# A change to a kernel

A Trainium2 kernel in raw Bass. Each change is traced through the code before it is run; then its result is given, and at the end why.

## The inputs

From the reference program:

~~~python
D_MODEL = 1024
BATCH = 1
SEQ = 256
DEPTH = 2
N_MIXERS = 2
ROPE_THETA = 500000.0
ROT_DIM = 16
Q_BLOCK = 128
NORM_EPS = 1e-6
NEG_INF = -1e30
DA_HEAD_DIM = 64
DA_V_DIM = 2 * DA_HEAD_DIM
DA_HEADS = D_MODEL // DA_V_DIM
NSA_HEAD_DIM = 64
NSA_HEADS = D_MODEL // NSA_HEAD_DIM
NSA_KV_GROUPS = 2
NSA_HEADS_PER_GROUP = NSA_HEADS // NSA_KV_GROUPS
NSA_CMP_BLOCK = 32
NSA_CMP_STRIDE = 16
NSA_CMP_HIDDEN = 4 * NSA_HEAD_DIM
NSA_SEL_BLOCK = 64
NSA_TOP_N = 16
NSA_WINDOW = 512
NSA_FORCE = 1e4
NSA_IN_DIM = NSA_HEADS * NSA_HEAD_DIM + 6 * NSA_KV_GROUPS * NSA_HEAD_DIM + 3 * NSA_HEADS
MOE_GROUPS = 4
MOE_EXPERTS_PER_GROUP = 8
MOE_EXPERTS = MOE_GROUPS * MOE_EXPERTS_PER_GROUP
MOE_TOP_K = 2
MOE_HIDDEN = D_MODEL // 4
N_MEM = 256
MLSTM_HEADS = 4
MLSTM_HEAD_DIM = D_MODEL // 16
MLSTM_WIDTH = MLSTM_HEADS * MLSTM_HEAD_DIM
MLSTM_CHUNK = 64
MLSTM_CONV = 4
CONF_CHANNELS = D_MODEL // 4
CONF_KERNEL = 31
FOX_HEADS = 8
FOX_HEAD_DIM = D_MODEL // 16
FOX_BLOCK = 128
def setup_inputs(seed=0):
    out = dict(first_inputs(seed))
    for name, value in second_inputs(seed + 1).items():
        if name != "x":
            out[name + "_2"] = value
    return out
def setup_inputs(seed=0):
    import zlib
    import numpy as np
    out = dict(_drawn_inputs(seed))
    spreads = {}
    factors = {'nsa_cmp_pos': 4.171,
     'nsa_cmp_b1': 8.0,
     'moe_b_group': 4.867,
     'moe_b_expert': 2.715,
     'mlstm_conv_b_2': 3.1,
     'mlstm_b_i_2': 64.0,
     'conf_ln_w_2': 3.873,
     'conf_ln_b_2': 2.941,
     'norm_xattn_w_2': 4.175,
     'norm_mem_w_2': 3.564,
     'norm_final_w_2': 8.416,
     'norm_ffn_w_2': 3.726}
    for name, (base, spread) in spreads.items():
        noise = np.random.default_rng([zlib.crc32(name.encode()), seed]).standard_normal(out[name].shape)
        drawn = base * np.exp(spread * noise) if base else spread * noise
        out[name] = __import__('jax').numpy.asarray(drawn.astype(out[name].dtype))
    for name, factor in factors.items():
        out[name] = (out[name] * factor).astype(out[name].dtype)
    return out
~~~

## The kernel

This version passes the check below. Parts that the changes do not touch are left out, as marked.

~~~python
import math
from contextlib import ExitStack
import numpy as np
import concourse.bass as bass
from concourse import mybir
P = 128
D = 1024
T = 256
KC = D // P
NTILE = 256
HID = 256
NEG = -1e30
# ... lines 13 to 24 left out
TAIL = 6
W2 = 17
FEW = 64
# ... lines 28 to 36 stand in the diff
ACT = mybir.ActivationFunctionType
AX = mybir.AxisListType
ROW_TILES = [
# ... lines 40 to 47 left out
for _t, _rows in enumerate(ROW_TILES):
    _at = 0
# ... lines 50 to 58 stand in the diff
    CAT[_name] = _at
    _at += _n
NCONST = _at
# ... lines 62 to 74 left out
TILE0, LIN0, OWNER = {}, {}, []
# ... lines 76 to 78 left out
    LIN0[_name] = len(OWNER)
# ... lines 80 to 102 left out
    return chunk_order(n).index((c, 1)) + 1
# ... lines 104 to 118 stand in the diff
UNITS = {"m0": 12, "m1": 12, "m2": 3 * M2}
# ... lines 120 to 140 left out
def emptied(who, lin):
    return sum(1 for w in OWNER[:lin + 1] if w == who)
def build(nc, t):
    ctx = ExitStack()
    with ctx:
# ... lines 146 to 148 left out
        def S(name):
            if name not in sems:
                sems[name] = ctx.enter_context(nc.semaphore(name))
            return sems[name]
        CON = sb("CON", [P, NCONST])
# ... lines 154 to 156 left out
        X = sb("X", [P, KC, T])
        H = sb("H", [P, KC, T])
        MEM = sb("MEM", [P, KC, T])
        BIG = sb("BIG", [P, 4 * KC, T])
        Q = BIG[:, 0:KC, :]
        K = BIG[:, KC:2 * KC, :]
        V = BIG[:, 2 * KC:3 * KC, :].rearrange("p (s c) t -> p s (c t)", s=2)
        O = BIG[:, 3 * KC:4 * KC, :]
        OTOK = O.rearrange("p (s c) t -> p s (c t)", s=2)
        YTOK = Q.rearrange("p (s c) t -> p s (c t)", s=2)
# ... lines 167 to 185 left out
        SQ = sb("SQ", [P, KC, T])
        ATT = sb("ATT", [P, 3, 2, 2, T])
        SM, PR, PN = (ATT[:, i] for i in range(3))
        PT = sb("PT", [P, 2, 2, T])
# ... lines 190 to 195 left out
        RS = sb("RS", [P, 2, T])
# ... lines 197 to 199 left out
        LAM = sb("LAM", [P, 16])
        LAMR = PN[:, 0, 0, :]
# ... lines 202 to 214 left out
        FIRST = sb("FIRST", [P, 4 * QMAX], I32)
        ITEMS = sb("ITEMS", [P, 2], I32)
# ... lines 217 to 228 left out
        PSB = [ctx.enter_context(nc.psum_tensor(f"B{i}", [P, 512], F32)) for i in range(8)]
# ... lines 230 to 236 stand in the diff
            a = CAT[name]
            return CON[0:rows, a:a + (n or dict(CONSTS)[name])]
        def col(name, i=0):
            return COLS[:, COL[name] + i:COL[name] + i + 1]
        ident = con("ident")
        def two(ap):
            return ap.rearrange("p (s t) -> p s t", s=2)
        def over2(ap):
            return ap.unsqueeze(1).to_broadcast([P, 2, T])
        causal = [con("causal")[:, 0:P], con("causal")[:, P:3 * P]]
# ... lines 247 to 292 left out
        ATTENDED = dict(STAGES)
        BEFORE, so_far = {}, (0, 0)
        for name, pairs in STAGES:
            BEFORE[name] = so_far
            so_far = (so_far[0] + len(pairs), so_far[1] + n_closed(pairs, len(pairs)))
        def outputs_of(tag, n):
            return BEFORE[tag][1] + n
# ... lines 300 to 312 left out
        NORMS = {"n0": (X, H, AG[:, 0, :], mods(0, 0)), "m0": (X, H, AG[:, 1, :], mods(0, 3)),
# ... lines 314 to 322 left out
        def nth(tag):
            return ORDER.index(tag) + 1
# ... lines 325 to 335 stand in the diff
            return (SLOT0[tag] + u) % RING
# ... lines 337 to 340 left out
            return S(f"f_in_{tag}{slot_of(tag, u)}"), (w * uses + (u // RING + 1)) * 16
# ... lines 342 to 348 stand in the diff
            sp.dma_start(BIG[:, 16:24, :].rearrange("p (s c) t -> p s (c t)", s=2),
                         t["x"].rearrange("(s p) d -> p s d", p=P)).then_inc(S("x_in"), 16)
            sp.dma_start(LAMR, t["lam"].to_broadcast([P, 256])).then_inc(S("small_in"), 16)
            sp.dma_start(SM[:, 0, 0, :].bitcast(I32), t["pos"].to_broadcast([P, T])).then_inc(S("small_in"), 16)
            def wait_free(holder):
                if holder is None:
                    return
                kind, n = holder
                if kind == "static":
                    sp.wait_ge(S("a_used"), n + 1)
            def load_unit(name, i, src):
# ... lines 360 to 363 left out
                sp.dma_start(W[:, slot, 0:width], src).then_inc(S(f"a_in{slot}"), 16)
# ... lines 365 to 378 left out
            def load_quads(tag, src):
# ... lines 380 to 389 left out
                sp.wait_ge(S(f"f_used_{tag}"), quads * 12)
            def load_wide(tag, src):
# ... lines 392 to 394 left out
                sp.wait_ge(S("plan"), NTH[tag] + 1)
                final = sp.value_load(ITEMS[0:1, 1:2], min_val=1 + TAIL, max_val=W2 - 1)
                with sp.Fori(0, final) as before:
                    first = sp.value_load(FIRST[0:1, bass.ds(before + 1, 1)], min_val=0, max_val=3 * M2 * (E2 - 1))
# ... lines 399 to 404 stand in the diff
                sp.dma_start(RB[:, :, :].rearrange("p a b -> p (a b)"),
                             t["route_b"].to_broadcast([P, 108])).then_inc(S("rest_in"), 16)
                sp.dma_start(PB[:, :], t["pre_b"]).then_inc(S("rest_in"), 16)
                sp.dma_start(W2D[:, :, :, :].rearrange("p a b c -> p (a b c)"), t["cmp_w2"]).then_inc(S("rest_in"), 16)
            for run in RUNS:
# ... lines 410 to 413 left out
                else:
                    for name in run:
# ... lines 416 to 418 left out
                        elif name.startswith("ada"):
                            for k in range(KC):
                                load_unit(name, k, t["ada"][KC * int(name[3:]) + k])
                            if name == "ada0":
# ... lines 423 to 432 stand in the diff
                return nc.tensor.matmul(out, lhsT, rhs, start=start, stop=stop, **kw)
            pe.wait_ge(S("con_in"), 16)
            pe.wait_ge(S("rows_in"), 64)
# ... lines 436 to 449 left out
            def ada_unit(i, k):
                slot, use = USE[AT[f"ada{i}", k]]
                pe.wait_ge(S(f"a_in{slot}"), 16 * use)
                if k == 0 and i >= 1:
                    pe.wait_ge(S("ada_copied"), i)
                for j in range(4):
                    last = mm(PSB[1][BLK * j:BLK * j + BLK, :], CACT[:, k, :], W[:, slot, 512 * j:512 * j + 512],
                              k == 0, k == KC - 1)
                last.then_inc(S("a_used"), 1)
            def ada_turn(i):
                pe.wait_ge(S("ada_copied"), i + 1)
                if i >= 1:
                    pe.wait_ge(S("mods"), i)
                for b in range(4):
                    last = nc.tensor.transpose(PSB[0][:, P * b:P * b + P], ADA_ROWS[i][:, P * b:P * b + P], ident)
                last.then_inc(S("ada_cols"), 1)
            def tile(name, i, src, tokens=False, nk=KC, fresh=None, halfway=None):
                (slot, use), q = USE[AT[name, i]], LIN0[name] + i
                pe.wait_ge(S(f"a_in{slot}"), 16 * use)
                if q >= 2:
                    pe.wait_ge(S(f"lin_{OWNER[q - 2]}"), emptied(OWNER[q - 2], q - 2))
# ... lines 471 to 479 stand in the diff
                            last = mm(o, src[:, k, s * P:s * P + P], w[:, k, :], k == 0, k == nk - 1)
# ... lines 481 to 485 left out
            def linear(name, src, tokens=False, nk=KC, fresh=None):
# ... lines 487 to 496 stand in the diff
                    last = mm(PSB[3][:, 0:T], con("mean_d"), SQ[:, k, :], k == 0, k == KC - 1)
                if i == 3:
                    last.then_inc(S("mean_sq"), 1)
            def norm(tag):
                for i in range(4):
                    mean_of(tag, i)
            def rope(tag, pairs, some):
                for r in some:
                    x, ready = pairs[r]
                    pe.wait_ge(S("lin_act"), ready)
                    if r >= 2:
                        pe.wait_ge(S(f"rope_use_{tag}"), r - 1)
                    mm(PSB[4 + r % 2][:, :], con("rope"), x.rearrange("p c t -> p (c t)"), True, True).then_inc(
                        S(f"rope_mm_{tag}"), 1)
            def steps(tag):
                pairs = ATTENDED[tag]
# ... lines 513 to 533 left out
                def turn(p):
# ... lines 535 to 538 left out
                    for u in x["turns"]:
                        bank = [PSB[6], PSB[2]][u]
                        for kt, kr in enumerate(x["rows"]):
                            for qt in range(2):
                                if full(x, kt, qt):
                                    last = nc.tensor.transpose(bank[0:kr, kt * T + qt * P:kt * T + qt * P + P],
                                                               a[:, u, qt, kt * P:kt * P + kr], ident)
                    last.then_inc(S("turned"), 1)
# ... lines 547 to 554 stand in the diff
                    for kt, kr in enumerate(x["rows"]):
# ... lines 556 to 562 left out
            def attend(tag):
# ... lines 564 to 571 stand in the diff
                        scores(p + 2)
                    for i, k in ada_units(tag, p):
# ... lines 574 to 592 stand in the diff
                    if r >= 1:
                        pe.wait_ge(S("group_rms"), 2 * (GROUPED[tag] + r) - 1)
                    mm(PSB[3][:, :], con(matrix), SQ[:, 2 * r:2 * r + 2, :].rearrange("p c t -> p (c t)"),
                       True, True).then_inc(S("group_mean"), 1)
            def route(tag, small):
                pe.wait_ge(S("rest_in"), 64)
                a, w = SAT[small]
                for k in range(KC):
                    pe.wait_ge(S("normed"), filled(tag) - KC + k + 1)
                    for s in range(2):
# ... lines 603 to 612 stand in the diff
                    for s in range(2):
                        for c in range(2):
# ... lines 615 to 621 stand in the diff
                mm(PSB[3][:, sets:2 * sets], con("ones"), m0, True, False)
# ... lines 623 to 629 stand in the diff
                def gather(w):
# ... lines 631 to 638 left out
                def quad(w):
# ... lines 640 to 672 left out
                    for r in range(4):
                        if r % 2 == 0:
                            pe.wait_ge(S(f"ytk_{tag}"), w * 2 + (r // 2 + 1))
                        if r >= 2:
                            pe.wait_ge(S(f"added_{tag}"), w * 4 + (r - 1))
                        for c in range(2):
                            k = 2 * r + c
# ... lines 680 to 686 stand in the diff
                with pe.Fori(1, quads) as w:
                    quad(w)
            def moe_wide(tag):
# ... lines 690 to 799 left out
                final = many + TAIL
# ... lines 801 to 803 left out
            def ffn(tag, n):
                base = AT[tag, (0, 0)]
                def gate_up(c):
# ... lines 807 to 810 left out
                        pe.wait_ge(S(f"up_{tag}"), c - 1)
# ... lines 812 to 817 stand in the diff
                    last.then_inc(S("a_used"), 2)
                def down(c):
# ... lines 820 to 822 left out
                    for k in range(KC):
                        for s in range(2):
                            a = 1024 * s + P * k
                            last = mm(PSB[4 + k // 2][:, (k % 2) * T:(k % 2) * T + T], W[:, slot, a:a + P],
# ... lines 827 to 833 stand in the diff
# ... lines 834 to 864 left out
            for k in range(KC):
                ada_unit(0, k)
            ada_turn(0)
# ... lines 868 to 889 stand in the diff
                tile("nsa_q", i, H)
# ... lines 891 to 901 left out
            for b in range(2):
                for kt in range(2):
# ... lines 904 to 912 stand in the diff
            pe.wait_ge(S("outputs"), outputs_of("a1", 8))
            linear("nsa_o", O)
# ... lines 915 to 917 left out
            for l in range(2):
# ... lines 919 to 921 left out
                for k in range(KC):
                    pe.wait_ge(S("normed"), filled(f"x{l}") - KC + k + 1)
# ... lines 924 to 993 left out
                pe.wait_ge(S("lin_act"), emptied("act", LIN0[f"x_q{l}"] + 1))
# ... lines 995 to 999 left out
                pe.wait_ge(S("outputs"), outputs_of(f"xt{l}", 4))
# ... lines 1001 to 1004 left out
# ... lines 1005 to 1013 stand in the diff
                                                   H[:, 2 * r + c, s * P:s * P + P], ident)
                last.then_inc(S("y_tr"), 1)
        @block.scalar
        def _(act):
            fn = nc.scalar.activation
            def lin(name, i, out, func=ACT.Copy):
                act.wait_ge(S("a_used"), AT[name, i] + 1)
                fn(out, two(PSB[(LIN0[name] + i) % 2][:, :]), func).then_inc(S("lin_act"), 1)
            def inverse_root(out, mean, name, count):
                fn(out, mean, ACT.Ln, bias=con("eps")).then_inc(S(name), 1)
                act.wait_ge(S(name), 2 * count - 1)
                fn(out, out, ACT.Exp, scale=-0.5).then_inc(S(name), 1)
            def norm_root(tag):
                act.wait_ge(S("mean_sq"), nth(tag))
# ... lines 1028 to 1031 left out
            def norm_shift(tag):
                _, dst, _, shift = NORMS[tag]
# ... lines 1034 to 1038 left out
            def norm(tag):
                norm_root(tag)
                norm_shift(tag)
# ... lines 1042 to 1046 left out
            def ada_copy(i):
                act.wait_ge(S("a_used"), AT[f"ada{i}", KC - 1] + 1)
                if i >= 1:
                    act.wait_ge(S("ada_cols"), i)
                fn(ADA_ROWS[i], PSB[1][:, :], ACT.Copy).then_inc(S("ada_copied"), 1)
            def steps(tag):
                pairs = ATTENDED[tag]
# ... lines 1054 to 1078 left out
                def outputs(p):
                    x = pairs[p]
                    if x["outs"]:
                        act.wait_ge(S("mixed"), p0 + p + 1)
                    for u, out in enumerate(x["outs"]):
                        fn(O[:, out, :], out_bank(pairs, p, u)[:, 0:T], ACT.Copy).then_inc(S("outputs"), 1)
                return exps, transposed, outputs
# ... lines 1086 to 1113 stand in the diff
                    if r >= 1:
                        act.wait_ge(S("group_done"), GROUPED[tag] + r)
                    inverse_root(RS[:, :, :], two(PSB[3][:, :]), "group_rms", GROUPED[tag] + r + 1)
# ... lines 1117 to 1122 left out
            def tokens(tag):
                for r in range(4):
                    act.wait_ge(S("htok_mm"), 4 * NTH[tag] + r + 1)
                    fn(HTOK[:, :, r * T:(r + 1) * T], two(PSB[4 + r][:, :]), ACT.Copy).then_inc(
                        S("htok"), 1)
            def moe_quads(tag):
                tokens(tag)
                def gathered(w):
# ... lines 1131 to 1134 left out
                def quad(w):
# ... lines 1136 to 1145 left out
                    for half in range(2):
# ... lines 1147 to 1154 stand in the diff
                with act.Fori(1, quads) as w:
                    quad(w)
            def moe_wide(tag):
# ... lines 1158 to 1160 left out
                def gathered(w):
# ... lines 1162 to 1205 left out
                final = many + TAIL
                put(final)
            def ffn(tag, n):
                base = AT[tag, (0, 0)]
                for c in range(n):
                    act.wait_ge(S("a_used"), base + after_up(n, c))
                    if c >= 2:
                        act.wait_ge(S(f"up_{tag}"), c - 1)
                    fn(A1[:, c % 2, :, :], two(PSB[2 * (c % 2)][:, :]), ACT.Silu).then_inc(S(f"silu_{tag}"), 1)
            act.wait_ge(S("con_in"), 16)
            act.wait_ge(S("cols_mm"), 1)
            for i in range(4):
                n = sum(k for _, k in ROW_TILES[i])
# ... lines 1219 to 1221 left out
            fn(CACT[:, :, :], cols8("c").unsqueeze(2).to_broadcast([P, KC, BLK]), ACT.Silu).then_inc(S("cact"), 1)
# ... lines 1223 to 1227 left out
            fn(SIN[:, :], SM[:, 1, 0, :], ACT.Sin).then_inc(S("tables"), 1)
            fn(COS[:, :], SM[:, 0, 0, :], ACT.Sin, scale=-1.0, bias=con("halfpi")).then_inc(S("tables"), 1)
            root_tables()
            act.wait_ge(S("lam_dot"), 1)
            fn(LAM[:, 2:4], LAM[:, 0:2], ACT.Exp).then_inc(S("lam_exp"), 1)
            ada_copy(0)
# ... lines 1234 to 1239 stand in the diff
            for i in range(4):
                lin("diff_k", i, K[:, 2 * i:2 * i + 2, :])
# ... lines 1242 to 1247 stand in the diff
            root_tables()
            norm("n1")
# ... lines 1250 to 1272 left out
            for l in range(2):
# ... lines 1274 to 1300 left out
                exps, transposed, outputs = steps(f"ml{l}")
# ... lines 1302 to 1365 left out
            def link(ins):
                pool_n[0] += 1
                ins.then_inc(S("pool_done"), 1)
                pool.wait_ge(S("pool_done"), pool_n[0])
# ... lines 1370 to 1392 left out
        def _(dve):
            done = [0]
            v = nc.vector
            def link(ins):
                done[0] += 1
                ins.then_inc(S("dve_done"), 1)
                dve.wait_ge(S("dve_done"), done[0])
            def squares_of(tag, i):
                src, c = NORMS[tag][0], 2 * i
                v.tensor_tensor(SQ[:, c:c + 2, :], src[:, c:c + 2, :], src[:, c:c + 2, :],
                                ALU.mult).then_inc(S("squares"), 1)
            def norm_squares(tag):
                for i in range(4):
                    if tag in ("n0", "mem"):
                        dve.wait_ge(S("x_cp"), i + 1 if tag == "n0" else i + 5)
                    squares_of(tag, i)
            def norm_apply(tag):
                src, dst, gain, shift = NORMS[tag]
                dve.wait_ge(S("rms"), 2 * nth(tag))
                for c in range(KC):
                    ins = v.scalar_tensor_tensor(out=(dst if shift is None else SQ)[:, c, :], in0=src[:, c, :],
                                                 scalar=gain[:, c:c + 1], in1=RS[:, 0, :],
                                                 op0=ALU.mult, op1=ALU.mult)
                    ins.then_inc(S("normed" if shift is None else "scaled"), 1)
                if shift is None:
                    dve.wait_ge(S("normed"), filled(tag))
            def norm(tag):
                norm_squares(tag)
                norm_apply(tag)
            def ada_take(i):
                dve.wait_ge(S("ada_cols"), i + 1)
                by_tile = lambda ap: ap.rearrange("p (j b) -> p j b", j=4)
                at = COL["ada_b"] + 16 * i
                ins = v.tensor_tensor(by_tile(MODS[:, 16 * i:16 * i + 16]),
                                      PSB[0][:, :].rearrange("p (b j r) -> p j b r", b=4, j=4)[:, :, :, 0],
                                      by_tile(COLS[:, at:at + 16]), ALU.add)
                ins.then_inc(S("mods"), 1)
                dve.wait_ge(S("mods"), i + 1)
                for part, gain in ((1, 0), (4, 1), (7, 2), (10, 3)):
                    if part // 2 == i:
                        link(v.scalar_tensor_tensor(out=AG[:, gain, :], in0=MODS[:, part * KC:part * KC + KC], scalar=1.0,
                                                    in1=cols8("norm_g", gain), op0=ALU.add, op1=ALU.mult))
# ... lines 1435 to 1485 left out
                            link(v.tensor_tensor(f, f, con("cmp_valid").unsqueeze(1).to_broadcast([P, 2, 2]), ALU.mult))
# ... lines 1487 to 1498 left out
            def attend(tag):
                pairs = ATTENDED[tag]
                front, back = steps(tag)
                def fronts(p):
                    for q in range(len(pairs)):
                        held = q - 1 if q and pairs[q - 1]["kind"] == "ml" else q - 2
                        if max(held, -1) == p:
# ... lines 1506 to 1528 stand in the diff
                if gate is None:
                    ins = v.tensor_tensor(X[:, 2 * i:2 * i + 2, :], two(bank[:, :]), X[:, 2 * i:2 * i + 2, :],
                                          ALU.add)
                else:
                    for s in range(2):
                        c = 2 * i + s
                        ins = v.scalar_tensor_tensor(out=X[:, c, :], in0=bank[:, s * T:s * T + T],
                                                     scalar=gate[:, c:c + 1], in1=X[:, c, :],
# ... lines 1537 to 1543 stand in the diff
                                    O[:, 2 * r:2 * r + 2, :], ALU.mult).then_inc(S("group_sq"), 1)
            def first_max(x, mx, n, hot, tmp, low):
# ... lines 1546 to 1551 left out
                link(v.tensor_tensor(hot[:, :, 0:n], tmp[:, :, 0:n],
                                     low.unsqueeze(2).to_broadcast([P, 2, n]), ALU.is_equal))
            def route(tag, k, w):
                v.memset(IPOS[:, :, :], -1.0)
                v.memset(IWT[:, :, :], 0.0)
                dve.wait_ge(S("rl"), NTH[tag] + 1)
                dve.wait_ge(S("rest_in"), 64)
                for s in range(2):
                    ins = v.tensor_tensor(LG[:, s, 0:w], LOGITS[s][:, 0:w], RB[:, k, 0:w], ALU.add)
                link(ins)
                ne = E2 if tag == "m2" else E1
# ... lines 1563 to 1640 left out
                    link(v.tensor_scalar(steps, con("iota")[:, 0:7], float(BLK), float(BLK), ALU.mult, ALU.add))
# ... lines 1642 to 1644 left out
                    link(v.tensor_tensor_scan(upto, own, con("zero")[:, 0:E1], 0.0, ALU.add, ALU.add))
                    link(v.tensor_tensor(before, upto, own, ALU.subtract))
                    link(v.tensor_tensor(sq[0], con("iota")[:, 0:XTRA].unsqueeze(2).to_broadcast([P, XTRA, E1]),
                                         by_item(before), ALU.subtract))
# ... lines 1649 to 1660 left out
                    link(v.tensor_tensor(sq[2], sq[1], by_item(con("iota")[:, 0:E1]), ALU.mult))
                    link(v.tensor_reduce(left[:, 0:XTRA], sq[2], AX.X, ALU.add))
                    v.tensor_scalar(FIRST[:, 0:E1], con("iota")[:, 0:E1], 3.0, None, ALU.mult)
                    v.tensor_scalar(FIRST[:, E1:E1 + XTRA], left[:, 0:XTRA], 3.0, None, ALU.mult)
                    link(v.tensor_scalar(steps[:, 0:4], con("iota")[:, 0:4], 4.0, None, ALU.mult))
# ... lines 1666 to 1693 left out
            def moe_wide(tag):
# ... lines 1695 to 1700 left out
                        ins = v.tensor_scalar(PICK[:, s, :], con("iota"), IPOS[:, s, at], None, ALU.is_equal)
# ... lines 1702 to 1732 left out
                        v.tensor_scalar(by_block(full), con("iota")[:, 0:3].unsqueeze(2).to_broadcast([P, 3, sets]),
                                        float(CAP), None, ALU.mult)
# ... lines 1735 to 1742 left out
                        link(v.tensor_tensor_scan(upto, big, con("zero")[:, 0:CANDS], 0.0, ALU.add, ALU.add))
                        link(v.tensor_tensor_scan(rest, small, con("zero")[:, 0:CANDS], 0.0, ALU.add, ALU.add))
# ... lines 1745 to 1773 left out
                        link(v.tensor_tensor(hot, con("iota")[:, 0:wmax].unsqueeze(2).to_broadcast([P, wmax, CANDS]),
                                             by_item(place), ALU.is_equal))
# ... lines 1776 to 1785 left out
                        link(v.tensor_copy(by_block(rest), each(con("iota")[:, 0:sets])))
# ... lines 1787 to 1843 left out
                    item(many + (p + 1), big, many + p, p == 0 or TAIL_BIG[p - 1])
# ... lines 1845 to 1851 stand in the diff
                    dve.wait_ge(S(f"silu_{tag}"), c + 1)
                    if c >= 2:
                        dve.wait_ge(S("a_used"), base + after_down(n, c - 2))
                    v.tensor_tensor(A2[:, c % 2, :, :], A1[:, c % 2, :, :], two(PSB[2 * (c % 2) + 1][:, :]),
# ... lines 1856 to 1864 stand in the diff
            norm_squares("n0")
            dve.wait_ge(S("small_in"), 32)
            link(v.tensor_copy(SM[:, 0, 1, :], SM[:, 0, 0, :].bitcast(I32)))
            link(v.tensor_scalar(SM[:, 1, 0, :], SM[:, 0, 1, :], con("invfreq"), None, ALU.mult))
# ... lines 1869 to 1877 left out
            v.tensor_scalar(SM[:, 1, 0, :], SM[:, 1, 0, :], 3.141592, -3.141592, ALU.min, ALU.max).then_inc(
# ... lines 1879 to 1892 left out
            v.tensor_scalar(LAM[:, 5:6], col("subln"), 1.0 - lam_init, None, ALU.mult)
# ... lines 1894 to 1899 stand in the diff
                v.tensor_tensor(MEM[:, c, :], MEM[:, c, :], RS[:, 1, :], ALU.mult).then_inc(S("normed"), 1)
            dve.wait_ge(S("normed"), filled("mem"))
# ... lines 1902 to 1920 stand in the diff
                for g in range(2):
# ... lines 1922 to 1927 left out
                v.tensor_copy(z[:, :, 30:32], COLS[:, COL["cmp_pos"] + 16 * kv:COL["cmp_pos"] + 16 * kv + 16]
                              .unsqueeze(2).to_broadcast([P, 16, 2])).then_inc(S("cmpz"), 1)
# ... lines 1930 to 1947 left out
# ... lines 1948 to 1954 stand in the diff
                dve.wait_ge(S("pre"), l + 1)
                dve.wait_ge(S("pre_zero"), 1)
                dve.wait_ge(S("rest_in"), 64)
                z = PRE[:, 1:3, :]
                for r, rows in enumerate((4, 4, 8)):
                    ins = v.tensor_scalar(PRE[0:rows, r, :], PRE[0:rows, r, :], PB[0:rows, 3 * l + r:3 * l + r + 1], None,
# ... lines 1961 to 1967 left out
                zero = con("zero", rows=8)
# ... lines 1969 to 2036 left out
# ... lines 2037 to 2043 stand in the diff
    c["ident"][i, i] = 1.0
# ... lines 2045 to 2085 left out
def lay_out(x):
# ... lines 2087 to 2091 left out
    rows = {"ada_b": r(x["ada_b"]), "c": r(x["c"]), "cmp_b1": r(x["nsa_cmp_b1"]), "subln": r(x["diff_subln_g"]),
# ... lines 2093 to 2150 left out
~~~

## The check

Each version is built for the chip and then run in the instruction-level simulator with its race detector on. The run must end, and the outputs must be finite and agree with the reference within bounds. A version can fail by a data race, a semaphore race, a deadlock, NaN or inf, wrong values, a read of memory that it has not written, or a refusal by the build. The simulator fills memory that was never written with NaN and refuses most reads of bytes that still belong to an earlier tile.

## Change 1, to the kernel above

~~~diff
--- before.py
+++ after.py
@@ -28,9 +28,7 @@
 CANDS = 3 * E2
 NFREE = 2048
 SETS_ADA = 2 * 6 * D // NFREE
-ADA_IN = {"a0": [(1, -2, 2), (1, -1, 4), (1, 0, 6), (1, 1, 8), (2, 3, 3), (2, 4, 6), (2, 5, 8)],
-          "a1": [(4, j - 2, j + 1) for j in range(8)] + [(5, j + 8, j + 1) for j in range(8)]}
-ADA_ROUTE = {"normed": (0, 3), "tokens": (3, 5), "counts": (5, 7), "gathered": (7, 8)}
+ADA_IN = {"a0": (4, {1: 0, 2: 2, 3: 4}), "a1": (1, {4: 0, 5: 9})}
 F32 = mybir.dt.float32
 I32 = mybir.dt.int32
 ALU = mybir.AluOpType
@@ -50,9 +48,10 @@
     for _name, _n in _rows:
         COL[_name] = _t * P + _at
         _at += _n
-CONSTS = [("ident", P), ("mean_d", P), ("mean_128", P), ("mean_64", P), ("mean_256", P),
-          ("rope", P), ("causal", 3 * P), ("zero", 2 * P), ("cmp_mask", 32), ("cmp_valid", 2),
-          ("iota", 96), ("tri", P), ("ones", P), ("invfreq", 1), ("eps", 1), ("halfpi", 1), ("sel", 8 * P)]
+CONSTS = [("ident", P), ("mean_d", P), ("invfreq", 1), ("eps", 1), ("halfpi", 1), ("mean_128", P), ("mean_64", P),
+          ("mean_256", P), ("rope", P), ("causal", 3 * P), ("zero", 2 * P), ("cmp_mask", 32), ("cmp_valid", 2),
+          ("iota", 96), ("tri", P), ("ones", P), ("sel", 8 * P)]
+NFIRST = 2 * P + 3
 CAT = {}
 _at = 0
 for _name, _n in CONSTS:
@@ -104,15 +103,12 @@
 def after_down(n, c):
     return chunk_order(n).index((c, 2)) + 1
 def ada_units(tag, j):
-    out, done = [], {}
-    for i, step, upto in ADA_IN.get(tag, []):
-        if step == j:
-            out += [(i, k) for k in range(done.get(i, 0), upto)]
-        done[i] = upto
-    return out
+    per, first = ADA_IN.get(tag, (1, {}))
+    return [(i, per * (j - j0) + r) for i, j0 in first.items() for r in range(per) if 0 <= j - j0 < KC // per]
 def ada_ended(tag, j):
-    return [i for i, step, upto in ADA_IN.get(tag, []) if step == j and upto == KC]
-RUNS = [("ada0", "diff_q", "diff_k", "diff_v", "ada1", "ada2", "diff_o", "ada3"), "m0",
+    per, first = ADA_IN.get(tag, (1, {}))
+    return [i for i, j0 in first.items() if j == j0 + KC // per - 1]
+RUNS = [("ada0", "diff_q", "diff_k", "diff_v", "ada1", "ada2", "ada3", "diff_o"), "m0",
         ("nsa_kv", "nsa_q", "cmp", "ada4", "ada5", "nsa_o"), "m1",
         ("mix_in0", "x_v0", "x_k0", "mix_o0", "x_q0", "x_o0", "d0", "mix_in1", "x_v1", "x_k1", "mix_o1", "x_q1",
          "x_o1"), "m2"]
@@ -230,7 +226,6 @@
         OBANK = [PSB[7], PSB[3]]
         LOGITS = [PSB[2], PSB[0]]
         MLMASK = [b[:, T:2 * T] for b in OBANK]
-        HEADSQ = [b[:, T:2 * T] for b in OBANK]
         TAIL_BIG = [False, True, False, True, False, False]
         LNMEAN, LNVAR = PSB[7][:, T:2 * T], PSB[3][:, T:2 * T]
         def con(name, n=None, rows=P):
@@ -325,11 +320,11 @@
         def filled(tag):
             return KC * (FILLED.index(tag) + 1)
         BEFORE_NORM = {"diff_o": "m0", "nsa_o": "m1", "mix_o0": "xa0", "x_o0": "d0", "mix_o1": "xa1", "x_o1": "m2"}
-        GROUPED = {"gm0": KC, "gm1": KC + 1}
+        GROUPED = {"g0": 0, "gm0": 4, "gm1": 5}
         def shifted(tag):
             return KC * sum(1 for n in ORDER[:nth(tag) - 1] if NORMS[n][3] is not None)
         SQF = SQ[:, :, :].rearrange("p c t -> p (c t)")
-        ADA_ROWS = [PT[:, 0, :, :].rearrange("p a t -> p (a t)") if i in (0, 3) else SQF[:, 0:512] for i in range(SETS_ADA)]
+        ADA_ROWS = [PT[:, 0, :, :].rearrange("p a t -> p (a t)")] + [SQF[:, 0:512]] * (SETS_ADA - 1)
         RAW = SQF[:, 0:4 * 260].rearrange("p (c t) -> p c t", c=4)
         CPAD = SQF[:, 1040:1040 + 2 * 286].rearrange("p (c t) -> p c t", c=2)
         def slot_of(tag, u):
@@ -342,7 +337,7 @@
         block = ctx.enter_context(nc.Block())
         @block.sync
         def _(sp):
-            sp.dma_start(CON[:, :], t["consts"]).then_inc(S("con_in"), 16)
+            sp.dma_start(CON[:, 0:NFIRST], t["consts"][:, 0:NFIRST]).then_inc(S("con_in"), 16)
             for i in range(4):
                 n = sum(k for _, k in ROW_TILES[i])
                 sp.dma_start(SQ[0:n, i, 0:P], t[f"rows{i}"]).then_inc(S("rows_in"), 16)
@@ -399,6 +394,7 @@
                     for u, (c, part) in enumerate(order):
                         load_item(tag, before + 1, u, src[bass.ds(first + (3 * c + part), 1)].rearrange("a p n -> p (a n)"))
             def load_rest():
+                sp.dma_start(CON[:, NFIRST:], t["consts"][:, NFIRST:]).then_inc(S("con_in"), 16)
                 sp.dma_start(BIG[:, 24:32, :].rearrange("p (s c) t -> p s (c t)", s=2),
                              t["mem"].rearrange("(s p) d -> p s d", p=P)).then_inc(S("mem_in"), 16)
                 sp.dma_start(SMW[:, :], t["small"]).then_inc(S("rest_in"), 16)
@@ -423,10 +419,11 @@
                                 load_rest()
                         else:
                             load_group(name)
-            sp.wait_ge(S("y_out"), 4)
-            sp.dma_start(t["out"].rearrange("(s p) d -> p s d", p=P),
-                         BIG[:, 0:8, :].rearrange("p (s c) t -> p s (c t)", s=2)).then_inc(S("out_done"), 16)
-            sp.wait_ge(S("out_done"), 16)
+            for r in range(4):
+                sp.wait_ge(S("y_out"), r + 1)
+                sp.dma_start(t["out"].rearrange("(s p) d -> p s d", p=P)[:, :, r * T:(r + 1) * T],
+                             YTOK[:, :, r * T:(r + 1) * T]).then_inc(S("out_done"), 16)
+            sp.wait_ge(S("out_done"), 64)
         @block.tensor
         def _(pe):
             def mm(out, lhsT, rhs, start, stop, **kw):
@@ -471,9 +468,7 @@
                 w = W[:, slot, 0:nk * NTILE].rearrange("p (k n) -> p k n", k=nk)
                 for s in range(2):
                     for k in range(nk):
-                        if fresh == "heads" and s == 0:
-                            pe.wait_ge(S("group_done"), k + 1)
-                        elif fresh and s == 0:
+                        if fresh and s == 0:
                             pe.wait_ge(S("normed"), filled(fresh) - KC + k + 1)
                         o = PSB[q % 2][:, s * T:s * T + T]
                         if tokens:
@@ -487,10 +482,16 @@
                 after = BEFORE_NORM.get(name)
                 for i in range(NTILES[name]):
                     tile(name, i, src, tokens, nk, fresh if i == 0 else None)
-                    if after and i:
-                        mean_of(after, i - 1)
+                    if after and i == 3:
+                        mean_along(after, 2)
                 if after:
-                    mean_of(after, 3)
+                    mean_along(after, 3)
+            def mean_along(tag, i):
+                pe.wait_ge(S("squares"), 4 * (nth(tag) - 1) + i + 1)
+                for k in ((0, 1) if i == 2 else (6, 7)):
+                    last = mm(PSB[3][:, 0:T], con("mean_d"), SQ[:, k, :], k == 0, k == 7)
+                if i == 3:
+                    last.then_inc(S("mean_sq"), 1)
             def mean_of(tag, i):
                 pe.wait_ge(S("squares"), 4 * (nth(tag) - 1) + i + 1)
                 for k in (2 * i, 2 * i + 1):
@@ -547,8 +548,6 @@
                 def mix(p):
                     x = pairs[p]
                     pe.wait_ge(S("turned_out"), p0 + p + 1)
-                    if tag == "a0" and p >= 2:
-                        pe.wait_ge(S("group_rms"), 2 * (p - 2) + 1)
                     before = (n_closed(pairs, p - 1) if p else 0) + max(1, len(x["outs"])) - 2
                     if x["first"] and before >= 1:
                         pe.wait_ge(S("outputs"), o0 + before)
@@ -564,8 +563,6 @@
                 scores, turn, mix = steps(tag)
                 n = len(ATTENDED[tag])
                 scores(0)
-                for i, k in ada_units(tag, -1):
-                    ada_unit(i, k)
                 scores(1)
                 for p in range(n):
                     if p + 2 < n:
@@ -574,19 +571,10 @@
                         ada_unit(i, k)
                     for i in ada_ended(tag, p - 2):
                         ada_turn(i)
-                    if tag == "a0" and p >= 2:
-                        head_mean(p - 2)
                     if p:
                         mix(p - 1)
                     turn(p)
-                if tag == "a0":
-                    head_mean(n - 2)
                 mix(n - 1)
-                if tag == "a0":
-                    head_mean(n - 1)
-            def head_mean(h):
-                pe.wait_ge(S("group_sq"), h + 1)
-                mm(HEADSQ[h % 2], con("mean_128"), SQ[:, 2 + h % 4, :], True, True).then_inc(S("group_mean"), 1)
             def group_mean(tag, matrix, n):
                 for r in range(n):
                     pe.wait_ge(S("group_sq"), GROUPED[tag] + r + 1)
@@ -603,10 +591,6 @@
                         last = mm(LOGITS[s][:, 0:w], H[:, k, s * P:s * P + P],
                                   SMW[:, a + k * w:a + k * w + w], k == 0, k == KC - 1)
                 last.then_inc(S("rl"), 1)
-            def ada_route(tag, point):
-                if tag == "m0":
-                    for k in range(*ADA_ROUTE[point]):
-                        ada_unit(3, k)
             def tokens_and_counts(tag):
                 sets = SETS[tag]
                 for r in range(4):
@@ -615,7 +599,6 @@
                             last = nc.tensor.transpose(PSB[4 + r][:, s * T + c * P:s * T + c * P + P],
                                                        H[:, 2 * r + c, s * P:s * P + P], ident)
                     last.then_inc(S("htok_mm"), 1)
-                ada_route(tag, "tokens")
                 pe.wait_ge(S("mask"), NTH[tag] + 1)
                 m0, m1 = MASK[:, 0, 0:sets], MASK[:, 1, 0:sets]
                 mm(PSB[3][:, 0:sets], con("tri"), m0, True, True)
@@ -623,7 +606,6 @@
                 mm(PSB[3][:, sets:2 * sets], con("tri"), m1, False, True)
                 mm(PSB[3][:, 2 * sets:3 * sets], con("ones"), m0, True, False)
                 mm(PSB[3][:, 2 * sets:3 * sets], con("ones"), m1, False, True).then_inc(S("count"), 1)
-                ada_route(tag, "counts")
                 pe.wait_ge(S("htok"), 4 * NTH[tag] + 4)
             def moe_quads(tag):
                 tokens_and_counts(tag)
@@ -680,7 +662,6 @@
                             last = mm(PSB[7 - r % 2][:, c * T:c * T + T], YTK4[:, k * P:k * P + P], PUT4, True, True)
                         last.then_inc(S(f"spread_{tag}"), 1)
                 gather(0)
-                ada_route(tag, "gathered")
                 quad(0)
                 pe.wait_ge(S("plan"), NTH[tag] + 1)
                 quads = pe.value_load(ITEMS[0:1, 0:1], min_val=QUADS, max_val=QMAX)
@@ -812,6 +793,8 @@
                     for half in range(2):
                         for s in range(2):
                             for k in range(KC):
+                                if c == 0 and half == 0 and s == 0:
+                                    pe.wait_ge(S("normed"), filled(tag) - KC + k + 1)
                                 a = 512 * (k % 4) + 256 * half + P * s
                                 last = mm(PSB[2 * (c % 2) + half][:, s * T:s * T + T],
                                           W[:, units[k // 4][0], a:a + P], H[:, k, :], k == 0, k == KC - 1)
@@ -827,7 +810,6 @@
                                       A2[:, c % 2, s, :], c == 0 and k % 2 == 0 and s == 0, False,
                                       skip_group_check=True)
                     last.then_inc(S("a_used"), 1)
-                pe.wait_ge(S("normed"), filled(tag))
                 gate_up(0)
                 for c in range(n):
                     if c + 1 < n:
@@ -868,22 +850,21 @@
             pe.wait_ge(S("mem_in"), 16)
             for r in range(4, 8):
                 turn_in(r)
+            pe.wait_ge(S("con_in"), 32)
             linear("diff_q", H, fresh="n0")
             norm("mem")
             linear("diff_k", H)
             for i in range(4):
                 tile("diff_v", i, H, tokens=True)
                 rope("r0", rope_pairs(0), (2 * i, 2 * i + 1))
+            pe.wait_ge(S("rope_use_r0"), 8)
             pe.wait_ge(S("lin_act"), emptied("act", LIN0["diff_v"] + 3))
-            for i, k in ada_units("a0", -2):
-                ada_unit(i, k)
-            pe.wait_ge(S("rope_use_r0"), 8)
             attend("a0")
-            linear("diff_o", O, fresh="heads")
-            ada_route("m0", "normed")
+            group_mean("g0", "mean_128", 4)
+            pe.wait_ge(S("group_done"), 4)
+            linear("diff_o", O)
             route("m0", "route0")
             moe_quads("m0")
-            ada_turn(3)
             norm("n1")
             linear("nsa_kv", H, fresh="n1")
             for i in range(4):
@@ -904,9 +885,6 @@
                     last = nc.tensor.transpose(PSB[7][:, (2 * b + kt) * P:(2 * b + kt) * P + P],
                                                K[:, 3 + 2 * b, kt * P:kt * P + P], ident)
             last.then_inc(S("kvt_mm"), 1)
-            pe.wait_ge(S("lin_act"), emptied("act", LIN0["nsa_q"] + 3))
-            for i, k in ada_units("a1", -2):
-                ada_unit(i, k)
             pe.wait_ge(S("cmp_kv"), 2)
             pe.wait_ge(S("kvt"), 1)
             attend("a1")
@@ -1005,9 +983,13 @@
                 else:
                     route(tag, "route2")
                     moe_wide(tag)
-            norm("y")
-            pe.wait_ge(S("normed"), filled("y"))
+            for j, i in enumerate((0, 2, 1, 3)):
+                pe.wait_ge(S("squares"), 4 * (nth("y") - 1) + j + 1)
+                for k in (2 * i, 2 * i + 1):
+                    last = mm(PSB[3][:, 0:T], con("mean_d"), SQ[:, k, :], k == 0, k == KC - 1)
+            last.then_inc(S("mean_sq"), 1)
             for r in range(4):
+                pe.wait_ge(S("normed"), filled("y") - KC + 2 * r + 2)
                 for s in range(2):
                     for c in range(2):
                         last = nc.tensor.transpose(PSB[4 + r][:, s * T + c * P:s * T + c * P + P],
@@ -1086,28 +1068,16 @@
             def attend(tag):
                 pairs = ATTENDED[tag]
                 exps, transposed, outputs = steps(tag)
-                n = len(pairs)
                 exps(0)
-                for p in range(n):
-                    if p + 1 < n:
+                for p in range(len(pairs)):
+                    if p + 1 < len(pairs):
                         exps(p + 1)
                     for i in ada_ended(tag, p):
                         ada_copy(i)
-                    if tag == "a0" and p >= 2:
-                        head_root(p - 2)
                     transposed(p)
                     if p:
                         outputs(p - 1)
-                if tag == "a0":
-                    head_root(n - 2)
-                outputs(n - 1)
-                if tag == "a0":
-                    head_root(n - 1)
-            def head_root(h):
-                act.wait_ge(S("group_mean"), h + 1)
-                if h >= 2:
-                    act.wait_ge(S("group_done"), h - 1)
-                inverse_root(RS[:, h % 2, :], HEADSQ[h % 2], "group_rms", h + 1)
+                outputs(len(pairs) - 1)
             def group_mean(tag, n):
                 for r in range(n):
                     act.wait_ge(S("group_mean"), GROUPED[tag] + r + 1)
@@ -1147,8 +1117,6 @@
                         fn(YTK4[:, 512 * half:512 * half + 512], PSB[4 + half][:, :], ACT.Copy).then_inc(
                             S(f"ytk_{tag}"), 1)
                 gathered(0)
-                if tag == "m0":
-                    ada_copy(3)
                 quad(0)
                 act.wait_ge(S("plan"), NTH[tag] + 1)
                 quads = act.value_load(ITEMS[0:1, 0:1], min_val=QUADS, max_val=QMAX)
@@ -1234,6 +1202,7 @@
             norm_shift("n0")
             for r in range(4, 8):
                 copy_in(r)
+            act.wait_ge(S("con_in"), 32)
             for i in range(4):
                 lin("diff_q", i, Q[:, 2 * i:2 * i + 2, :])
             norm_root("mem")
@@ -1242,6 +1211,7 @@
             for i in range(4):
                 lin("diff_v", i, V[:, :, i * NTILE:(i + 1) * NTILE])
             attend("a0")
+            group_mean("g0", 4)
             norm("m0")
             route("m0")
             moe_quads("m0")
@@ -1506,23 +1476,10 @@
                             front(q)
                 fronts(-1)
                 for p in range(len(pairs)):
-                    if tag == "a0" and p >= 2:
-                        head_square(p - 2)
-                    if tag == "a0" and p >= 3:
-                        head_scale(p - 3)
                     back(p)
                     fronts(p)
                     for i in ada_ended(tag, p - 2):
                         ada_take(i)
-            def head_square(h):
-                dve.wait_ge(S("outputs"), outputs_of("a0", h + 1))
-                if h >= 4:
-                    dve.wait_ge(S("group_mean"), h - 3)
-                v.tensor_tensor(SQ[:, 2 + h % 4, :], O[:, h, :], O[:, h, :], ALU.mult).then_inc(S("group_sq"), 1)
-            def head_scale(h):
-                dve.wait_ge(S("group_rms"), 2 * (h + 1))
-                v.scalar_tensor_tensor(out=O[:, h, :], in0=O[:, h, :], scalar=LAM[:, 5:6], in1=RS[:, h % 2, :],
-                                       op0=ALU.mult, op1=ALU.mult).then_inc(S("group_done"), 1)
             def residual(name, i, gate=None):
                 dve.wait_ge(S("a_used"), AT[name, i] + 1)
                 bank = PSB[(LIN0[name] + i) % 2]
@@ -1537,7 +1494,13 @@
                                                      op0=ALU.mult, op1=ALU.add)
                 ins.then_inc(S("lin_dve"), 1)
                 dve.wait_ge(S("lin_dve"), emptied("dve", LIN0[name] + i))
-                squares_of(BEFORE_NORM[name], i)
+                tag, c = BEFORE_NORM[name], 2 * i
+                if i in (0, 3):
+                    squares_of(tag, i)
+                else:
+                    link(v.tensor_tensor(SQ[:, c:c + 2, :], X[:, c:c + 2, :], X[:, c:c + 2, :], ALU.mult))
+                    dve.wait_ge(S("squares"), 4 * (nth(tag) - 1) + i)
+                    v.tensor_tensor(SQ[:, 0:2, :], SQ[:, 0:2, :], SQ[:, c:c + 2, :], ALU.add).then_inc(S("squares"), 1)
             def group_squares(tag, n):
                 for r in range(n):
                     v.tensor_tensor(SQ[:, 2 * r:2 * r + 2, :], O[:, 2 * r:2 * r + 2, :],
@@ -1845,7 +1808,9 @@
                 final = many + TAIL
                 for r in range(2):
                     added(final, r)
-                dve.wait_ge(S(f"added_{tag}"), final * 4 + 4)
+                    dve.wait_ge(S(f"added_{tag}"), final * 4 + (2 * r + 2))
+                    squares_of("y", r)
+                    squares_of("y", r + 2)
             def ffn(tag, n):
                 base = AT[tag, (0, 0)]
                 for c in range(n):
@@ -1856,9 +1821,9 @@
                                     ALU.mult).then_inc(S(f"up_{tag}"), 1)
                 dve.wait_ge(S("a_used"), base + after_down(n, n - 1))
                 for b in range(4):
-                    ins = v.tensor_tensor(X[:, 2 * b:2 * b + 2, :], two(PSB[4 + b][:, :]),
-                                          X[:, 2 * b:2 * b + 2, :], ALU.add)
-                link(ins)
+                    link(v.tensor_tensor(X[:, 2 * b:2 * b + 2, :], two(PSB[4 + b][:, :]),
+                                         X[:, 2 * b:2 * b + 2, :], ALU.add))
+                    squares_of("x1", b)
             dve.wait_ge(S("con_in"), 16)
             dve.wait_ge(S("rows_in"), 64)
             dve.wait_ge(S("cols_mm"), 1)
@@ -1894,6 +1859,7 @@
             ada_take(0)
             norm_apply("n0")
             dve.wait_ge(S("normed"), filled("n0"))
+            dve.wait_ge(S("con_in"), 32)
             norm_squares("mem")
             dve.wait_ge(S("rms"), 2 * nth("mem"))
             for c in range(KC):
@@ -1902,19 +1868,21 @@
             dve.wait_ge(S("tables"), 2)
             rope("r0", rope_pairs(0))
             attend("a0")
-            head_square(KC - 2)
-            head_scale(KC - 3)
-            head_square(KC - 1)
-            head_scale(KC - 2)
-            head_scale(KC - 1)
+            dve.wait_ge(S("outputs"), outputs_of("a0", 8))
+            group_squares("g0", 4)
+            for r in range(4):
+                dve.wait_ge(S("group_rms"), 2 * (r + 1))
+                for s in range(2):
+                    c = 2 * r + s
+                    ins = v.scalar_tensor_tensor(out=O[:, c, :], in0=O[:, c, :], scalar=LAM[:, 5:6],
+                                                 in1=RS[:, s, :], op0=ALU.mult, op1=ALU.mult)
+                ins.then_inc(S("group_done"), 1)
             for i in range(4):
                 residual("diff_o", i, mods(0, 2))
             norm_apply("m0")
             route("m0", 0, 36)
             moe_quads("m0", mods(0, 5))
-            norm_squares("n1")
-            ada_take(3)
-            norm_apply("n1")
+            norm("n1")
             dve.wait_ge(S("lin_act"), emptied("act", LIN0["nsa_kv"]))
             for kv in range(2):
                 z = CMPZ[:, kv].rearrange("p a t -> p (a t)").rearrange("p (m n) -> p m n", m=16)
@@ -1948,7 +1916,9 @@
             moe_quads("m1", mods(1, 5))
             norm("f1")
             for l in range(2):
-                norm(f"x{l}")
+                if l == 0:
+                    norm_squares("x0")
+                norm_apply(f"x{l}")
                 v.memset(RAW[:, :, 0:3], 0.0).then_inc(S("pads"), 1)
                 v.memset(CPAD[:, :, 0:30], 0.0).then_inc(S("pads"), 1)
                 dve.wait_ge(S("pads"), 2 * l + 2)
@@ -2037,7 +2007,7 @@
                 else:
                     route(tag, 2, E2)
                     moe_wide(tag)
-            norm("y")
+            norm_apply("y")
 def constants():
     c = {n: np.zeros((P, k), np.float32) for n, k in CONSTS}
     i = np.arange(P)
~~~

### Trace

1. The diff, in order.
 - ADA_IN, ada_units, ada_ended: which ada units run at which attend step. ADA_ROUTE goes.
 - CONSTS reordered, NFIRST = 2*128+3 = 259. RUNS puts ada3 before diff_o.
 - HEADSQ goes. GROUPED gets g0: 0, gm0: 4, gm1: 5. ADA_ROWS[3] moves from PT to SQF[0:512].
 - SP: CON in two DMAs on con_in; output in four DMAs on out_done.
 - PE: mean_along (SQ, PSB[3]), head_mean removed, group_mean g0, per-k normed waits in ffn, y mean order 0,2,1,3, con_in 32, two pre-attend ada blocks removed.
 - ACT: head_root removed, group_mean g0, con_in 32.
 - DVE: residual folds squares into SQ[0:2]; squares for y and x1 move earlier; g0 loop.

2. CON split. `ident`, `mean_d`, `invfreq`, `eps`, `halfpi` occupy 128+128+3 = 259 columns, equal to NFIRST. The ranges are disjoint. Early printed readers use ident (turns), mean_d (n0), invfreq, eps and halfpi. PE waits 32 before diff_q, ACT before lin diff_q, DVE before squares of mem. `rope`, `zero` and `tri` have later printed readers. Some early left-out lines cannot be checked.

3. Can `wait_ge(S("con_in"), 16)` be met by a mix of both DMAs? The Trainium skill's DMA page warns that two DMAs in flight on one semaphore can fill each other's count. load_rest follows eight load_unit calls of ada0. load_unit calls wait_free, whose static holder needs `a_used >= n + 1`. The ring size line is left out. A quad has 12 units, which is regular if RING divides 12. Twelve 8 KiB slots next to X, H, MEM (24 KiB), BIG 32, SQ 8, ATT 12, PT 4, CON 11, HTOK 8, A1/A2 and the rest would strain about 208 KiB, so 4 or 6 is the likely ring. With 6, ada0 unit 6 waits a_used 1, which PE raises only after `pe.wait_ge(S("con_in"), 16)`. The second CON DMA then starts after the first is complete. This closes if RING is below 8; it stays the main doubt.

4. Ada schedule in a0, 8 pairs. ada1: steps 0 and 1, four units each; ada2: 2 and 3; ada3: 4 and 5. Copies by ACT at p = 1, 3, 5; turns and takes at p = 3, 5, 7, all below 8. PE at p=2 needs ada_copied 2: ACT at p=1 has it. ACT ada_copy(2) at p=3 needs ada_cols 2, from PE ada_turn(1) at p=3, before PE mix(2). PE at p=4 needs ada_copied 3, from that same ACT p=3. ada_copy(3) needs ada_cols 3, from PE p=5, which needs mods 2, DVE p=3. PE p=7 needs mods 3, DVE p=5. No cycle shows. RUNS lists ada1, ada2, ada3, diff_o, the order in which PE raises a_used.

5. Ada schedule in a1. ada4: steps 0..7, turn at 9; ada5: steps 9..16, turn and take at p = 18, so 19 pairs are needed. The old version ended ada5 at 15 and took at 17, so at least 18 pairs exist. Three branches over 16 heads taken two at a time suggest 24. The list is left out, but 18 exactly would be odd.

6. Removed wait before a1: `lin_act >= emptied("act", LIN0["nsa_q"] + 3)`. ada_unit(4,0) writes PSB[1] with k=0 after scores(0..2). Has ACT emptied the nsa_q bank? The rope helper waits `lin_act >= ready` for each pair, and scores consume the roped Q; their waits sit in left-out lines. The kvt and cmp_kv waits also come later than the projections. Nothing printed leaves the bank exposed.

7. SQF[0:512] as ADA_ROWS[3]. ada_copy(3) waits ada_cols 3, so PE has read rows 2. DVE group_squares("g0") overwrites SQ[0:2] after ada_take(3), which waited ada_cols 4. Ordered.

8. g0. DVE waits eight outputs, then writes SQ pairs and raises group_sq. PE r=0 writes PSB[3], last read by ACT outputs: covered by group_sq. PE r=1 waits group_rms 1, the Ln that read the bank. ACT r=1 waits group_done 1 before rewriting RS. DVE r=0 waits group_rms 2, r=3 waits 8. PE waits group_done 4 before diff_o reads O. Totals are 4, matching GROUPED gm0 = 4, and one for gm0 gives gm1 = 5.

9. residual squares. i=0: SQ[0:2], squares base+1. i=1: SQ[2:4] linked, wait base+1, add into SQ[0:2], base+2. i=2: SQ[4:6], wait base+2, add, base+3. i=3: SQ[6:8], base+4. PE waits base+3 and reads k 0,1 with start at 0; waits base+4, reads 6,7 with stop at 7. PE reads SQ[0:2] only after the last addition, and all eight chunks are counted. The same-engine read-after-write pairs the skill's Vector page warns about have semaphore waits.

10. ffn. gate_up(0) waits normed for k=0 before its first matmul, on half 0 and s=0; later passes have all eight. Normed follows the x_o0 residuals, so PSB[0] and PSB[1] are free. DVE links each X pair, then squares_of("x1", b); the loop skips x1's norm_squares, so four increments remain. x0 keeps its own. PE mean_of for x1 writes PSB[3] only after DVE has read it as an up bank.

11. y. `added(final, r)` then wait final*4 + 2r+2, then squares of r and r+2: order 0,2,1,3, the PE order, with start at k=0 and stop at k=7, and count base+j+1. Does added(final, 1) read PSB[3] while PE starts the mean? The quad form adds from PSB[7] and PSB[6]; wide banks are left out. Whether added(·,r) covers pairs r and r+2 is also left out, though the PE order fits it. PE transposes wait normed 2r+2 for H[:, 2r+c]. SP waits y_out r+1, writes disjoint columns, and waits 64 in total.

12. Weighing. The riskiest new access is the second CON DMA sharing con_in with a wait at 16, closed by the slot wait if the ring has fewer than eight slots. Next come the y squares ahead of added(final, 1) and the removed nsa_q wait. No printed line fails, so the forecast is a pass, with a semaphore race as the leading alternative.

Verdict before the run: it passes the check (chance of passing: 74 in 100).

### Result

The version failed with a semaphore race.

~~~text
SemaphoreRace: SP (I-68) increments semaphore 100:con_in from 16 to 32 and is not ordered after Activation (I-10372)'s wait for it >= 16, which can be met by SP (I-52) (incremented it to 16) and also by this update: on hardware the wait may pass after either.
~~~

## Trying a fix

Step 3 found this: the update from 16 to 32 is SP I-68, the second `CON` DMA; Activation I-10372 waits for 16, met by SP I-52. No slot wait orders I-68 after either. SP must wait for `con_in` 16 before I-68, which covers every engine's wait for 16 at once.

~~~diff
--- before.py
+++ after.py
@@ -395,4 +395,5 @@
                         load_item(tag, before + 1, u, src[bass.ds(first + (3 * c + part), 1)].rearrange("a p n -> p (a n)"))
             def load_rest():
+                sp.wait_ge(S("con_in"), 16)
                 sp.dma_start(CON[:, NFIRST:], t["consts"][:, NFIRST:]).then_inc(S("con_in"), 16)
                 sp.dma_start(BIG[:, 24:32, :].rearrange("p (s c) t -> p s (c t)", s=2),
~~~

The second DMA is issued only after the first one's full 16 has arrived, so its increment follows everything that a wait for 16 counted. The waits for 32 still count both. The first DMA depends on nothing, so no deadlock comes in. What remains is a fault that the first one hid: an early left-out reader of a late constant, the removed `nsa_q` wait or the earlier squares of `y`. Chance of passing: 75 in 100.

The patched version passed the check.

The run confirms the cause and that one wait in SP suffices; the patched version was not run on a chip. It cures the fault: the first `CON` DMA has landed before the second is issued, for all engines' waits for 16, and the waits for 32 stay right. It gives up the overlap of the first `CON` DMA with the second and with SP's later loads. No other printed place needs mending.

## Why change 1 failed

An increment that a wait for at least a count did not count is safe when it is ordered after the wait, or after the increments that the wait counted. It races only when it is ordered after neither.

The Trainium skill's DMA page gives the physical reason. A count of 16 sums up to 16 independent engines, so one engine may post for both DMAs while another has not landed the first. The wait for 16 alone then does not show on a chip that the first `CON` DMA has landed (not run).

In the original kernel a single DMA raised `con_in`.

The trace in hindsight. Step 3 found the right semaphore and both increments, then let the case close "if RING is below 8". That ring size was a guess. Its own space figures did not support it: the listed buffers come to roughly 107 KiB, and twelve 8 KiB slots add 96, about 203 of 208 KiB before what it lumps as "the rest". Some of these buffers may be views of others, since their declarations are left out, so twelve is tight but not excluded, and twelve divides twelve as well. The printed `if holder is None: return` shows that a load without a holder waits for nothing.

The form of the argument was sound. Had a slot wait held SP until PE passed its own wait for 16, the first DMA would have landed before the second was issued, and that would have covered ACT and DVE too. What was missing is the slot wait itself: no printed line shows that one of the eight `ada0` loads has a holder. Step 12 nevertheless leaned on it. The forecast should have been a failure by a semaphore race.

Step 5's "24" pairs was likewise a guess, but it bears on nothing here. The patched version passed, so the other doubts of step 12 did not show as faults in the check.

To carry over. When one DMA is split into two on the same semaphore, check for every engine that waits for the first count that the second DMA is issued only after that engine's wait or after the first DMA has landed, or that every wait asks for the full total. An order through a slot ring counts only once the number of free first loads is known.
